# A change to a kernel

A Trainium2 kernel in Tile. Each change is traced through the code before it is run; then its result is given, and at the end why.

## The inputs

From the reference program:

~~~python
D_MODEL = 1024
BATCH = 1
SEQ = 1024
DEPTH = 2
DEC_BATCH = 1
DEC_SEQ = 64
PAST_LEN = 2048
CHUNK = 64
N_A = DEPTH // 2
N_B = DEPTH - N_A
EPS = 1e-6
D_INNER = 2 * D_MODEL
SSM_HEAD_DIM = 64
SSM_HEADS = D_INNER // SSM_HEAD_DIM
SSM_GROUPS = 4
HEADS_PER_GROUP = SSM_HEADS // SSM_GROUPS
SSM_STATE = 128
CONV_W = 4
CONV_DIM = D_INNER + 2 * SSM_GROUPS * SSM_STATE
IN_PROJ = D_INNER + CONV_DIM + SSM_HEADS
ATT_HEAD_DIM = 64
ATT_HEADS = D_MODEL // ATT_HEAD_DIM
ATT_DIM = ATT_HEADS * ATT_HEAD_DIM
BAND_CHUNKS = 8
BAND_PAST = BAND_CHUNKS * CHUNK
REL_CLIP = 256
FFN_HIDDEN = ((8 * D_MODEL + 3 * 256 - 1) // (3 * 256)) * 256
kernel_name = 'hybrid_ssd_chunkband_stream_step'
_drawn_inputs = setup_inputs
def setup_inputs(seed: int = 0) -> dict:
    key = jax.random.key(seed)
    ks = jax.random.split(key, 24)
    f32 = jnp.float32
    def nrm(k, shape, scale):
        return scale * jax.random.normal(k, shape, f32)
    cache_rows = min(BAND_PAST, PAST_LEN)
    dt0 = jnp.exp(jax.random.uniform(ks[10], (N_A, SSM_HEADS), f32, math.log(1e-3), math.log(1e-1)))
    dt_bias = dt0 + jnp.log(-jnp.expm1(-dt0))
    A_log = jnp.log(jax.random.uniform(ks[11], (N_A, SSM_HEADS), f32, 1.0, 16.0))
    return {
        'x_prompt': nrm(ks[0], (BATCH, SEQ, D_MODEL), 1.0),
        'x_sample': nrm(ks[1], (DEC_BATCH, DEC_SEQ, D_MODEL), 1.0),
        'state_ssm': nrm(ks[2], (N_A, DEC_BATCH, SSM_HEADS, SSM_HEAD_DIM, SSM_STATE), 0.5),
        'state_conv': nrm(ks[3], (N_A, DEC_BATCH, CONV_W - 1, CONV_DIM), 1.0),
        'cache_k': nrm(ks[4], (DEC_BATCH, cache_rows, ATT_HEADS, ATT_HEAD_DIM), 1.0),
        'cache_v': nrm(ks[5], (DEC_BATCH, cache_rows, ATT_HEADS, ATT_HEAD_DIM), 1.0),
        'norm_w': 1.0 + nrm(ks[6], (DEPTH, 4, D_MODEL), 0.05),
        'ssm_w_in': nrm(ks[7], (N_A, D_MODEL, IN_PROJ), D_MODEL ** -0.5),
        'ssm_conv_w': nrm(ks[8], (N_A, CONV_W, CONV_DIM), CONV_W ** -0.5),
        'ssm_conv_b': nrm(ks[9], (N_A, CONV_DIM), 0.02),
        'ssm_dt_bias': dt_bias,
        'ssm_A_log': A_log,
        'ssm_D': 1.0 + nrm(ks[12], (N_A, SSM_HEADS), 0.1),
        'ssm_norm_w': 1.0 + nrm(ks[13], (N_A, D_INNER), 0.05),
        'ssm_w_out': nrm(ks[14], (N_A, D_INNER, D_MODEL), D_INNER ** -0.5),
        'kv_norm_w': 1.0 + nrm(ks[15], (D_MODEL,), 0.05),
        'w_kv': nrm(ks[16], (D_MODEL, 2 * ATT_DIM), D_MODEL ** -0.5),
        'attn_w_q': nrm(ks[17], (N_B, D_MODEL, ATT_DIM), D_MODEL ** -0.5),
        'attn_rel_bias': nrm(ks[18], (N_B, ATT_HEADS, 2 * REL_CLIP + 1), 0.3),
        'attn_w_o': nrm(ks[19], (N_B, ATT_DIM, D_MODEL), ATT_DIM ** -0.5),
        'ffn_w_in': nrm(ks[20], (DEPTH, D_MODEL, 2 * FFN_HIDDEN), D_MODEL ** -0.5),
        'ffn_w_out': nrm(ks[21], (DEPTH, FFN_HIDDEN, D_MODEL), FFN_HIDDEN ** -0.5),
    }
def setup_inputs(seed=0):
    import zlib
    import numpy as np
    out = dict(_drawn_inputs(seed))
    spreads = {}
    factors = {}
    for name, (base, spread) in spreads.items():
        noise = np.random.default_rng([zlib.crc32(name.encode()), seed]).standard_normal(out[name].shape)
        drawn = base * np.exp(spread * noise) if base else spread * noise
        out[name] = __import__('jax').numpy.asarray(drawn.astype(out[name].dtype))
    for name, factor in factors.items():
        out[name] = (out[name] * factor).astype(out[name].dtype)
    return out
~~~

## The kernel

This version passes the check below. Parts that the changes do not touch are left out, as marked.

~~~python
from contextlib import ExitStack
import concourse.bass as bass
import concourse.tile as tile
from concourse import mybir
from concourse.masks import make_identity
from concourse._compat import with_exitstack
F32 = mybir.dt.float32
F32R = mybir.dt.float32r
I32 = mybir.dt.int32
AF = mybir.ActivationFunctionType
ALU = mybir.AluOpType
PSUM = bass.MemoryType.PSUM
DRAM = bass.MemoryType.DRAM
P = 128
D = 1024
KD = D // P
TP = 1024
TS = 64
T = TP + TS
SL = [(0, 384), (384, 384), (768, 320)]
NSL = len(SL)
QS = [(0, 256), (256, 256), (512, 288), (800, 288)]
BO, BN = (0, 512), (512, 576)
# ... lines 24 to 26 left out
XT = 16
NG = 4
FT = 22
AH = 16
WIN = 640
PAST = 512
EPS = 1e-6
AT = mybir.DependencyInfo(mybir.DependencyClass.Sync, mybir.DependencyReason.DATA)
GAP_A, GAP_B = 1.8, 1.2
RB_WAIT = 4.8
CHW = ((13.1, 8.8, 18.0), (7.5, 6.0, 20.5)), ((9.0, 5.2, 15.0), (10.5, 8.0, 21.0))
AT_W1, AT_W2 = 6.0, 2.5
# ... lines 39 to 57 stand in the diff
LP = (
    0.9999999952872192, -0.49999902422775894, 0.33329962416592135, -0.24954133655590638, 0.19675939255794184,
    -0.15305592567202259, 0.1060365487830191, -0.05695953421233773, 0.01985146233978301, -0.003244025172564292,
)
MMR = 2360.0
C_NW = 0
C_KVW = 64
# ... lines 65 to 69 left out
def nwc(layer, i):
    return C_NW + (layer * 4 + i) * 8
class Stream:
# ... lines 73 to 75 left out
    def spawn(self, gen, delay=0.0):
        self.tasks.append([self.t + delay, None, gen])
    def _step(self, task):
        try:
            got = next(task[2])
# ... lines 81 to 87 left out
    def pump(self):
        moved = True
        while moved:
            moved = False
            for task in list(self.tasks):
                if task[0] <= self.t and (task[1] is None or task[1]()):
                    self._step(task)
                    moved = True
    def run(self, cost):
        self.t += cost
        self.pump()
    def wait_for(self, cond):
        for _ in range(4000):
            if cond():
                return
            self.t += 0.25
            self.pump()
        raise RuntimeError("side tasks are stuck")
    def flush(self):
        self.wait_for(lambda: not self.tasks)
class Ring:
    def __init__(self, pool, tag, bufs, shape, dtype=F32):
        self.pool, self.tag, self.bufs, self.shape, self.dtype = pool, tag, bufs, shape, dtype
        self.live = 0
    def free(self, n=1):
        return self.live + n <= self.bufs
    def get(self):
        assert self.free(), self.tag
        self.live += 1
        return self.pool.tile(self.shape, self.dtype, tag=self.tag, bufs=self.bufs, name=self.tag)
    def put(self, n=1):
        self.live -= n
        assert self.live >= 0, self.tag
# ... lines 121 to 125 left out
class Cells:
    def __init__(self, n, *rings):
        self.n, self.rings, self.cur = n, [[r, m] for r, m in rings], None
    def left(self):
        return self.cur["left"] if self.cur else 0
    def room(self, k):
        have = self.left()
        for r, m in self.rings:
            have += min(m, r.bufs - r.live) * (r.shape[1] // self.n)
        return have >= k
    def get(self):
        if not self.left():
            for rm in self.rings:
                r = rm[0]
                if rm[1] and r.free():
                    rm[1] -= 1
                    self.cur = dict(t=r.get(), ring=rm, left=r.shape[1] // self.n, live=0, all=r.shape[1] // self.n)
                    break
            else:
                raise AssertionError("no cell is free")
        c = self.cur
        i = c["all"] - c["left"]
        c["left"] -= 1
        c["live"] += 1
        return c["t"][:, i * self.n:(i + 1) * self.n], c
    def put(self, cell):
        c = cell[1]
        c["live"] -= 1
        if c["live"] == 0 and (c["left"] == 0 or c is self.cur):
            if c is self.cur:
                self.cur = None
            c["ring"][0].put()
            c["ring"][1] += 1
class Lent:
    def __init__(self, ring):
        self.ring, self.cap, self.live = ring, 0, 0
    def free(self):
        return self.live < self.cap and self.ring.free()
    def get(self):
        self.live += 1
        return self.ring.get()
    def put(self):
        self.live -= 1
        self.ring.put()
class Weights:
    def __init__(self, nc, raw, hl, half, tt):
        self.nc, self.raw, self.hl, self.half, self.tt = nc, raw, hl, half, tt
        self.tc, self.pri, self.nsc = None, 0, 0
        self.lq, self.sq, self.ready, self.eng = [], [], [], None
        self.raws, self.lent = [raw], None
        self.hx, self.used = Ring(None, "hx", 0, hl.shape, hl.dtype), []
    def plan(self, *items):
        for it in items:
            it = dict(it)
            it["raw"], it["of"] = [], []
            self.lq.append(it)
            self.sq.append(it)
# ... lines 183 to 200 left out
    def room(self):
        return self.hl.free() or self.hx.free()
# ... lines 203 to 213 left out
    def pair(self, it):
        r0, r1 = it["raw"]
        b11, b21, b12, b22 = r0[:, :512], r0[:, 512:], r1[:, :512], r1[:, 512:]
# ... lines 217 to 243 left out
        for key, src in (("ta", ta), ("tb", tb)):
# ... lines 245 to 254 left out
    def part(self, it, key, ring, v, eng=None, acc=None):
# ... lines 256 to 260 left out
        if it.get("acc"):
            acc = it["src"][0]
# ... lines 263 to 285 left out
    def get(self):
        self.advance()
        assert self.ready, "no room for the next weights"
        return self.ready.pop(0)
    def put(self, half=False):
        (self.half if half else self.used.pop(0)).put()
        self.advance()
P1, P2, P3, P4, P5, P6, P7 = range(7)
# ... lines 294 to 302 left out
):
    nc = tc.nc
    V, A, G, PE = nc.vector, nc.scalar, nc.gpsimd, nc.tensor
    ctx.enter_context(tc.manual_schedule(engines={mybir.EngineType.PE}))
    st = Stream()
    def pool(es, name, bufs=1, **kw):
        return es.enter_context(tc.tile_pool(reuse_waits="tile", name=name, bufs=bufs, **kw))
    cp = pool(ctx, "cp")
    dr = ctx.enter_context(tc.tile_pool(name="dr", bufs=1, space=DRAM))
# ... lines 312 to 324 left out
    A.activation(ones[:, 0:1], ones[:, 0:1], AF.Square)
    idle = pax.tile([P, 512], F32, tag="ax", name="idle")
    for _ in range(17):
        PE.matmul(idle[:, :P], ones, ones, start=True, stop=True)
    rst = cp.tile([P, NCH, NG], F32, name="rst")
    x1d = dr.tile([P, KD, T], F32, name="x1d")
    x2d = dr.tile([P, KD, T], F32, name="x2d")
    x3d = dr.tile([P, KD, T], F32, name="x3d")
    yd_ = dr.tile([P, XT, T], F32, name="yscr")
# ... lines 334 to 339 stand in the diff
    RX = Ring(None, "rx", 0, [P, 1024])
    W = Weights(
        nc, Ring(wp, "raw", RAWB, [P, 1024]), Ring(wp, "hl", HLB, [P, 2, 1024], F32R),
        Ring(None, "half", 0, [P, 2, 512], F32R), Ring(None, "tt", 0, [P, 1024]),
    )
    W.tc, W.lent = tc, Lent(RX)
    W.raws.append(W.lent)
    UC = Cells(384, (R, 99))
    def v4(t, n):
        return t[:, :4 * n].rearrange("p (k n) -> p k n", k=4)
    def rr(ap):
        return ap.bitcast(F32R)
    def col(c):
        return pcs[:, c:c + 1]
    side = [None]
    def ax(name):
        if side[0] and name in ("nst", "nbp"):
            return side[0].tile([P, 512], F32, tag="yy", name=name)
        return pax.tile([P, 512], F32, tag="ax", name=name)
    def mm(name):
        return pmm.tile([P, 512], F32, tag="mm", name=name)
    kvw = pcs[:, C_KVW:C_KVW + 8]
    qw = pcs[:, nwc(1, 0):nwc(1, 0) + 8]
    def passes(ps, w, rhs, ks, n, parts=2, first=True, last=True):
        h, v = w["w"]
        nk = len(ks)
        cut = (nk + parts - 1) // parts
        for i, (kw, k) in enumerate(ks):
            h_, l_ = h[:, kw * P:(kw + 1) * P], v[:, kw * P:(kw + 1) * P]
            xh, xl = rhs(k)
# ... lines 370 to 376 left out
        ps_ = mm("mm") if pl is None else pl.tile([P, 512], F32, tag="mm", name="mmx")
# ... lines 378 to 380 left out
    def ssum_start(n):
        t = nsb.tile([P, 384], F32, tag="ssum", bufs=3, name="ssum")
        if n % P:
            G.memset(t[:, n:], 0.0)
        return t
    def add_sq(ssum, src, n, first, eng=None):
        if first:
            A.activation(ssum[:, :n], src, AF.Square)
        else:
            q = nsb.tile([P, 384], F32, tag="sq", bufs=2, name="sq")
            A.activation(q[:, :n], src, AF.Square)
            (eng or G).tensor_tensor(ssum[:, :n], ssum[:, :n], q[:, :n], op=ALU.add)
    def rstd(ssum, inv, r, nb, more=None):
# ... lines 394 to 419 left out
    def bcast(r, a, n, rb=None):
# ... lines 421 to 423 left out
        if rb is None:
            rb = nsb.tile([P, 384], F32, tag="rb", bufs=1, name="rb")
        A.activation(rb[:, :n], bp[:, a:a + n], AF.Copy, scale=RL)
        return rb[:, :n]
    def rb_steps(ssum, n, out, wait=None, rb=None, more=None):
        nb = (n + P - 1) // P
        nr = nss.tile([P, 4], F32, tag="nr", bufs=2, name="nr")
        rstd(ssum, 1.0 / D, nr[:, :nb], nb, more)
        yield 0.3, wait or RB_WAIT
        with tc.high_priority(HIP):
            out.append(bcast(nr, 0, n, rb))
        yield 0.35, 0
    def apply_split(src, rb, wcol, n, dh, dl, eng=0):
# ... lines 437 to 473 left out
    stage = [None]
# ... lines 475 to 495 left out
    def project(qs, uq, y, src, after=None, early=None, pl=None, begun=None):
        ss = {}
# ... lines 498 to 537 left out
    with ExitStack() as es:
        pyy = es.enter_context(tc.tile_pool(reuse_waits="tile", name="pyy", bufs=4, space=PSUM))
        sb1 = es.enter_context(tc.tile_pool(reuse_waits="tile", name="sb1", bufs=1))
        sb2 = es.enter_context(tc.tile_pool(reuse_waits="tile", name="sb2", bufs=2))
# ... lines 542 to 564 left out
        def table_task():
# ... lines 566 to 589 left out
            with tc.high_priority(HIP):
                for s, (o, n) in enumerate(SL):
                    ps = pyy.tile([P, 512], F32, tag="yy", name="acT")
                    for i in range(3):
                        c = 3 * s + i
                        L = CHL[c]
# ... lines 596 to 680 left out
        def ssd_out():
            banks = []
            for j, s, xsT, CT, MT, ea, xd, hs in held:
                yp = pyy.tile([P, 512], F32, tag="yy", name="yp")
                banks.append([yp])
                for i in range(3):
                    L = CHL[3 * s + i]
# ... lines 688 to 692 left out
            for bk, (j, s, xsT, CT, MT, ea, xd, hs) in zip(banks, held):
                yo = pyy.tile([P, 512], F32, tag="yy", name="yo")
                bk.append(yo)
                for i in range(3):
                    L = CHL[3 * s + i]
# ... lines 698 to 707 left out
        def ssd_task(j, s):
# ... lines 709 to 728 left out
            tc.add_manual_dep(x.ins, last.ins.name, AT, reason="one table load")
# ... lines 730 to 831 left out
        stage[0] = lambda: sb2.tile([P, 390], F32, tag="craw", bufs=4, name="yt")
        xss, done = [], []
# ... lines 834 to 872 left out
        def start_norm(s, wait):
# ... lines 874 to 879 left out
            yield 0, wait
# ... lines 881 to 891 left out
        first = [("B", 0), ("C", 0), ("x", 0)]
# ... lines 893 to 895 left out
        def scale_dt(s):
            st.wait_for(lambda: s in done)
# ... lines 898 to 917 left out
                ps = mm("mm") if i else pl.tile([P, 512], F32, tag=tg, name="mmp")
# ... lines 919 to 931 left out
        side[0] = pyy
# ... lines 933 to 956 left out
        st.wait_for(lambda: 0 in uy[0] and R.free(4))
# ... lines 958 to 960 left out
        st.wait_for(lambda: so["D"] == 3 * XT and len(rst_done) == NG * NSL)
        side[0] = None
    class Ops:
        def __init__(self, b, layer):
            self.layer, self.b, self.n, self.hl, self.rings, self.y = layer, b, BN[b] // 2, {}, {}, {}
            self.plain = {}
    OPI = dict(a11=0, s2=1, a12=2, s3=5, s1=3, a22=6, s4=4)
    def op_build(ops, done, when=lambda: True):
# ... lines 969 to 985 left out
        def split(nm_, keep=False):
            if nm_ == "a21":
                yield 0, 0, lambda: R.free(2)
                got = [(R.get(), R) for _ in range(2)]
            else:
                yield 0, 0, lambda: some(2)
                got = [take(*rings) for _ in range(2)]
            h, l_ = (rr(v4(t, n)) for t, _ in got)
# ... lines 994 to 1029 left out
    def chain(layer, q, y, ss, cw, xsrc, xout, cpre, done):
# ... lines 1031 to 1034 left out
        got = [take(*rings) for _ in range(2)]
# ... lines 1036 to 1041 left out
        with tc.high_priority(CHP[layer][q // 2]):
            for h in range(2):
                for m in range(4):
                    ym = y[h][:, m, :]
                    V.scalar_tensor_tensor(ym, ym, col(cw + 4 * h + m), out[0], op0=ALU.mult, op1=ALU.mult)
                V.tensor_tensor(y[h], y[h], xr[h], op=ALU.add)
                A.activation(xr[h], y[h], AF.Square)
                nc.sync.dma_start(xout[:, 4 * h:4 * h + 4, o:o + n], y[h])
# ... lines 1050 to 1052 left out
        for _, r in got:
            r.put()
        yield 0, w_pre
        out = []
        yield from rb_steps(s2, n, out, w_rb)
        for m in range(KD):
            ym = y[m // 4][:, m % 4, :]
            with tc.high_priority(CHP[layer][q // 2]):
                V.scalar_tensor_tensor(ym, ym, col(cpre + m), out[0], op0=ALU.mult, op1=ALU.mult)
# ... lines 1062 to 1076 stand in the diff
        for t_, i, q in [(t_, i, q) for t_ in ts for i, q in (((0, 0), (1, 0), (0, 1), (1, 1)) if first else ((0, 0), (0, 1), (1, 0), (1, 1)))]:
            if (t_, i) not in ws:
                ws[t_, i] = W.get()
# ... lines 1080 to 1086 stand in the diff
                    A.activation(x, ps[:, :n], AF.Silu)
# ... lines 1088 to 1104 stand in the diff
            for k in range(4):
                wh, wl = h[:, c0 + k * P:c0 + (k + 1) * P], v[:, c0 + k * P:c0 + (k + 1) * P]
                PE.matmul(ps, wh, ah[:, k, :], start=(k == 0), stop=False)
                PE.matmul(ps, wh, al[:, k, :], start=False, stop=False)
                PE.matmul(ps, wl, ah[:, k, :], start=False, stop=(k == 3))
                if k == 1:
                    st.run(6 * n / MMR)
            st.t += 6 * n / MMR
            if b in ends:
                for r in ops[b].rings[i]:
                    r.put()
            with tc.high_priority(HIP):
                if p_ == P1:
                    x["p1"] = t_new("p1")
                    A.copy(x["p1"], ps)
                elif p_ == P6:
                    x["u2"] = t_new("u2")
                    V.tensor_tensor(x["u2"], ps, x["p1"], op=ALU.add)
                elif p_ == P2:
                    V.tensor_tensor(x["p1"], ps, x["p1"], op=ALU.add)
                    A.activation(x["p1"], x["p1"], AF.Silu)
                elif p_ == P7:
                    x["u3"] = t_new("u3")
                    V.tensor_tensor(x["u3"], ps, x["u2"], op=ALU.add)
                elif p_ == P5:
                    x["c22"] = t_new("c22")
                    V.tensor_tensor(x["c22"], ps, x["u3"], op=ALU.add)
                    V.tensor_tensor(x["u2"], ps, x["u2"], op=ALU.add)
                elif p_ == P4:
# ... lines 1134 to 1187 stand in the diff
                        for m in ms:
                            xps[m] = mm("xp") if m > 3 else px.tile([P, 512], F32, tag="mm", name="xp")
                            PE.matmul(xps[m][:, :n], ident, xs[m][0], start=True, stop=False)
                    got = next(steps)
                    hold(range(4))
                    yield got
# ... lines 1194 to 1200 stand in the diff
                            A.copy(ym, xps[m][:, :n])
                        else:
                            V.tensor_tensor(ym, ym, xs[m][0], op=ALU.add)
# ... lines 1204 to 1250 stand in the diff
                for ts in PGS:
                    if ts == PGS[1]:
                        W.hx.bufs = 0
# ... lines 1254 to 1315 stand in the diff
            if rb_out is None:
                st.flush()
    def start_ssd(ops, px, after, dn):
        st.wait_for(lambda: RX.free(4))
        for q in range(2):
            ops[0].y[q] = [v4(RX.get(), QS[q][1]) for _ in range(2)]
        project((0, 1), uy[1], ops[0].y, ya, lambda q, ss: after(q, ops[0].y[q], ss), pl=px)
        st.spawn(op_build(ops[0], dn, lambda: 3 in uy[1]))
        st.wait_for(lambda: 2 in uy[0] and R.free(4))
        for q in (2, 3):
            ops[1].y[q] = [v4(R.get(), QS[q][1]) for _ in range(2)]
        project((2, 3), uy[0], ops[1].y, None, pl=px)
        project((2, 3), uy[1], ops[1].y, ops[1].y, lambda q, ss: after(q, ops[1].y[q], ss), pl=px)
        st.spawn(op_build(ops[1], dn))
# ... lines 1330 to 1345 left out
    done = done2
    uo, part_o = {}, {}
    with ExitStack() as es:
        psS = es.enter_context(tc.tile_pool(reuse_waits="tile", name="psS", bufs=2, space=PSUM))
        sb2 = es.enter_context(tc.tile_pool(reuse_waits="tile", name="sba2", bufs=2))
# ... lines 1351 to 1380 left out
        def evk(j):
            d = kqv[j]
            def f(s, p_):
                n = SL[s][1]
                st.wait_for(lambda: ("rb", s) in done)
# ... lines 1386 to 1397 left out
                if s:
                    a_, b_, c_ = (128, 384, 0) if s == 1 else (0, 320, 256)
                    nc.sync.dma_start(kT_o[j * P:(j + 1) * P, c_:c_ + b_ - a_], kf[:, a_:b_])
            return f
        def evq(j):
            def f(s, p_):
                n = SL[s][1]
                Q = [[sb2.tile([P, 384], F32R, tag=f"Q{x}{e}", bufs=2, name=f"Q{x}{e}") for x in "hl"] for e in range(2)]
# ... lines 1406 to 1418 left out
                for i in range(3):
                    st.spawn(att_task(j, 3 * s + i), 5.0 + 0.1 * i)
            return f
        v_done = []
        def v_task(j, s, vt):
            Vn = kqv[j]["V"][s] = sb2.tile([P, 3, P], F32, tag="Vn", bufs=KBUF, name="Vn")
            pt = ax("vtp")
            for i in range(3):
                PE.transpose(pt[:, i * P:(i + 1) * P], vt[:, i * P:(i + 1) * P], ident)
            V.tensor_copy(Vn, pt[:, :3 * P].rearrange("p (a b) -> p a b", b=P))
            yield 0.33, 0
            v_done.append((j, s))
        def evv(j):
            def f(s, p_):
                o, n = SL[s]
                vt = sb2.tile([P, 384], F32, tag="kqv", bufs=2, name="vt")
                with tc.high_priority(HIP):
                    V.tensor_tensor(vt[:, :n], p_[:, :n], rba[s][:, :n], op=ALU.mult)
                if s == 1:
                    nc.sync.dma_start(vT_o[j * P:(j + 1) * P, 0:256], vt[:, 128:384])
                if s == 2:
                    G.memset(vt[:, n:], 0.0)
                    nc.sync.dma_start(vT_o[j * P:(j + 1) * P, 256:576], vt[:, :320])
                st.spawn(v_task(j, s, vt), 3.0 if j else 5.0)
            return f
        state = dict(score=(0, -1), out=(0, -1))
        def att_task(j, b):
# ... lines 1446 to 1451 left out
            L = CHL[b]
            if b < 8:
                k0 = max(0, b - 4)
# ... lines 1455 to 1457 left out
            else:
                k0, w_, half = 0, WIN, 512
# ... lines 1460 to 1512 left out
        def values(blocks):
            cost = 0
            while blocks:
                j, s, i, L, nkt, w_, k0, PTs = blocks.pop(0)
# ... lines 1517 to 1519 left out
                po = pos["po"]
# ... lines 1521 to 1549 left out
        def build_o():
            for q, (o, n) in enumerate(QS):
                got = []
                of = ((0,), (0, 1), (1, 2), (2,))[q]
                for kh in range(2):
                    nk = 4 - (kh and q < 2)
                    yield 0, 0, lambda: R.free(3) and all((j, s) in att_done for j in range(4 * kh, 4 * kh + nk) for s in of)
                    f, h, l_ = v4(R.get(), n), rr(v4(R.get(), n)), rr(v4(R.get(), n))
# ... lines 1558 to 1562 left out
                if nk == 3:
                    part_o[q] = got
                    yield 0, 0, lambda: all((7, s) in att_done for s in of)
                    for s in of:
                        a, b = max(o, SL[s][0]), min(o + n, SL[s][0] + SL[s][1])
                        src = last_o[s][:, a - SL[s][0]:b - SL[s][0]]
# ... lines 1569 to 1579 left out
        for s in range(2):
            st.wait_for(lambda: s in done)
# ... lines 1582 to 1587 left out
        st.wait_for(lambda: 2 in done)
        yY.close()
        for nm_, bf in (("sb1", 1), ("sb3", 3)):
            late[nm_] = es.enter_context(tc.tile_pool(reuse_waits="tile", name="sba" + nm_, bufs=bf))
# ... lines 1592 to 1601 left out
        st.wait_for(lambda: ("rb", 2) in done)
        for ps, e in zip(kv2, (evk, evv)):
# ... lines 1604 to 1643 left out
        st.wait_for(lambda: 0 in part_o and R.free(2))
        y0 = [v4(R.get(), QS[0][1]) for _ in range(2)]
# ... lines 1646 to 1672 left out
    yY = ExitStack()
    def start_att(ops, px, after, dn):
        st.wait_for(lambda: RX.free(4))
# ... lines 1676 to 1683 left out
        st.wait_for(lambda: 2 in uo and R.free(4))
# ... lines 1685 to 1727 left out
    d["w_f2"] = np.stack([_tiles(w) for w in i["ffn_w_out"]])
# ... lines 1729 to 1764 left out
~~~

## The check

Each version is built for the chip and then run in the instruction-level simulator with its race detector on. The run must end, and the outputs must be finite and agree with the reference within bounds. A version can fail by a data race, a semaphore race, a deadlock, NaN or inf, wrong values, a read of memory that it has not written, or a refusal by the build. The simulator fills memory that was never written with NaN and refuses most reads of bytes that still belong to an earlier tile. Tile gives a tile its slot at its first write; tiles of one tag take their slots in the order in which the code first writes them, while other ready work may be reordered; a deadlock over slots is found when the kernel is built.

## Change 1, to the kernel above

~~~diff
--- before.py
+++ after.py
@@ -39,19 +39,25 @@
 SSD_GAP, SSD_D = 4.4, 8.0
 ST_W, ST_RB = (6.5, 22.0, 22.0), (6.0, 1.0, 1.0)
 TB_W, TB_V = 1.0, 10.0
-ES = 0.5, 0.5, 0.0
+ES = 0.5, 0.5, 0.4, 0.0
 OS = 1.9, 1.4
-EP_W, ER_W, EQ_W = (9.4, 9.4, 2.2), (8.9, 8.9, 3.3), (11.0, 11.0)
+EP_W, ER_W, EQ_W = (4.0, 9.4, 2.0, 2.2), (8.9, 8.9, 5.0, 3.3), (11.0, 4.0)
 HIP = 3000
 BYP = 0, 0, 800, 800
 CHP, OPP = ((300, 1500), (1500, 1500)), ((0, 1200), (1200, 1200))
-LDP, ENP, ATP = 1500, (0, 0, 1500), 1000
+LDP, ENP, ATP = 1500, (0, 0, 0, 1500), 1000
 RWP = 3000, 0, 0
 KBUF = 5
 RAWB, HLB, SGB = 2, 3, 5
 NR, NRX = 16, 13
 PGS = (0,), (1,), (2,), (3,), (4,), (5,)
 NB0 = 6
+HF = FT // 2
+ORD = [i + HF * e for i in range(HF) for e in range(2)]
+KORD = [*range(6, HF), *range(NB0 // 2, 6), *range(NB0 // 2)]
+SUM_W, SUM_LD, SUM_OP, SUM_GAP, SUM_H, SUM_P, SUM_C = 4.0, 12.0, 0.5, 9.0, 6.0, 2.0, 256
+FO, SO = (0, 800), (256, 512)
+WCH = ((6, 5), (0, 6))
 BIG, TOP = 1e30, 3e38
 NACC = 3
 RL, RP = 0.274060676, (-5.145514965, 10.804858208, -11.997578621, 8.987062454)
@@ -334,6 +340,8 @@
     ac_ = dr.tile([HEADS, NCH * P], F32, name="ascr")
     od_ = dr.tile([P, KD, T], F32, name="oscr")
     hd_ = [dr.tile([P, FT, T], F32, name=f"hscr{i}") for i in range(2)]
+    hsm_ = [dr.tile([P, 4, HF, T // 2], F32, name=f"hsum{i}") for i in range(2)]
+    wsm_ = [dr.tile([P, 4, 4, HF * P], F32, name=f"wsum{i}") for i in range(2)]
     xTv = xT.rearrange("(t p) n -> p t n", p=P)
     yTv = yT_o.rearrange("(t p) n -> p t n", p=P)
     R = Ring(rp, "r", NR, [P, 1152])
@@ -1062,15 +1070,23 @@
         done.append(q)
     def ffn_plan(layer):
         w1, w2 = w_f1[layer], w_f2[layer]
-        W.plan(*[dict(src=[w1[i]], acc=t_ < NACC or t_ == NB0 - 1) for t_ in range(NB0) for i in (t_, FT + t_)])
+        W.plan(*[dict(src=[w1[i]], acc=t_ < NACC or t_ == NB0 - 1) for t_ in range(NB0) for i in (ORD[t_], FT + ORD[t_])])
         for t_ in [*range(NB0, FT), *range(NB0)]:
-            W.plan(dict(src=[w1[t_], w1[FT + t_]], pacc=t_ in (NB0, NB0 + 1)))
-        for s in range(NSL):
-            for m in range(KD):
-                for k0, nk in KCH:
-                    W.plan(dict(src=[w2[m][:, k0 * P:(k0 + nk) * P]], n=nk * P))
-    KCH = ((0, 8), (8, 8), (16, 6))
-    def plain_pairs(ts, ops, hd, px, tmp):
+            W.plan(dict(src=[w1[ORD[t_]], w1[FT + ORD[t_]]], pacc=t_ in (NB0, NB0 + 1)))
+        for p_, x, y, _ in PROD2:
+            for g in range(4):
+                for k0, nk in WCH:
+                    if y is None:
+                        src = w2[2 * g + x[1]][:, (x[0] * HF + k0) * P:(x[0] * HF + k0 + nk) * P]
+                    else:
+                        src = wsm_[layer][:, y, g, k0 * P:(k0 + nk) * P]
+                    W.plan(dict(src=[src], n=nk * P))
+    PROD2 = [
+        (P1, (0, 0), None, (0, 1)), (P6, None, 0, (0, 1)), (P2, (1, 0), None, (0, 1)), (P7, None, 3, (0, 1)), (P5, None, 2, (0, 1)),
+        (P4, None, 1, (0,)), (P3, (1, 1), None, (0,)), (P4, None, 1, (1,)), (P3, (1, 1), None, (1,)),
+    ]
+    ACT2 = {P1: (0, 0), P6: 2, P2: (1, 0), P7: 0, P5: 1, P4: (1, 1), P3: 3}
+    def plain_pairs(ts, ops, px, tmp, put):
         n = ops.n
         first = ts == PGS[0]
         xs, ws = {}, {}
@@ -1080,7 +1096,7 @@
             st.wait_for(lambda: all(a_ in ops.plain for a_ in (f"a{q + 1}1", f"a{q + 1}2")))
             uq = ops.plain[f"a{q + 1}1"] + ops.plain[f"a{q + 1}2"]
             if i == 0:
-                xs[t_, q] = tmp.tile([P, n], F32, tag=("p1", "u3")[q] + f"{t_ % 2}", name="x")
+                xs[t_, q] = tmp.tile([P, n], F32, tag=(("u3", "c22"), ("p1", "u2"))[t_ // 2 % 2][q] + f"{t_ % 2}", name="x")
             x = xs[t_, q]
             def gate(ps):
                 with tc.high_priority(HIP):
@@ -1088,17 +1104,20 @@
             def mult(ps):
                 with tc.high_priority(HIP):
                     V.tensor_tensor(x, ps[:, :n], x, op=ALU.mult)
-                nc.sync.dma_start(hd[:, t_, q * n:(q + 1) * n], x)
+                put(0, t_, q, x, SUM_P)
             unit(ws[t_, i], uq, n, mult if i else gate, pl=px)
             if q:
                 W.put()
-    def run_pair(t_, pr, bs, ends, ops, hd, px, tmp, apart=False):
+    def run_pair(t_, pr, bs, ends, ops, px, tmp, ey, put, apart=False):
         tb = {b: {} for b in bs}
         for (p_, key, c0, i), b in [(x, b) for b in bs for x in PRODS] if apart else [(x, b) for x in PRODS for b in bs]:
             h, v = pr[key]
             n, x = ops[b].n, tb[b]
             def t_new(tag):
-                return tmp.tile([P, n], F32, tag=f"{tag}{b if len(bs) > 1 else t_ % 2}", name=tag)
+                if tag in ("p1", "u2"):
+                    return tmp.tile([P, n], F32, tag=f"{tag}{b if len(bs) > 1 else t_ % 2}", name=tag)
+                e = b if len(bs) > 1 else t_ // 2 % 2
+                return (tmp if t_ % 2 else ey).tile([P, n], F32, tag=f"{tag}{e}", name=tag)
             st.wait_for(lambda: i in ops[b].hl)
             ah, al = ops[b].hl[i]
             ps = (px.tile([P, 512], F32, tag="mm", name="px") if p_ != P1 else mm("px"))[:, :n]
@@ -1134,54 +1153,114 @@
                     V.tensor_tensor(x["u3"], ps, x["u3"], op=ALU.add)
                     A.activation(x["u3"], x["u3"], AF.Silu)
                     G.tensor_tensor(x["u3"], x["u3"], x["c22"], op=ALU.mult)
-                    nc.sync.dma_start(hd[:, t_, BO[b] + n:BO[b] + 2 * n], x["u3"])
+                    put(b, t_, 1 - b, x["u3"], SUM_H)
                 else:
                     V.tensor_tensor(x["u2"], ps, x["u2"], op=ALU.add)
                     G.tensor_tensor(x["c22"], x["p1"], x["u2"], op=ALU.mult)
-                    nc.sync.dma_start(hd[:, t_, BO[b]:BO[b] + n], x["c22"])
+                    put(b, t_, b, x["c22"], SUM_H)
             st.pump()
             if p_ in (P2, P7, P4, P3) and b == bs[-1]:
                 W.put(p_ == P3)
     yY = ExitStack()
     def back(layer, start, cpost, xsrc, xmid, cpre, cpost2, xout, rb_out, done2):
         hd = hd_[layer]
-        dn, ops, phase, hid = [], [Ops(0, layer), Ops(1, layer)], [0], [{}, {}, {}]
+        dn, ops, phase, hid = [], [Ops(0, layer), Ops(1, layer)], [0], {}
         with ExitStack() as es:
             px = pool(es, f"px{layer}", 4, space=PSUM)
             RX.pool, RX.bufs = pool(es, f"rx{layer}"), NRX
-            sgp = pool(es, f"sg{layer}")
-            stage[0] = lambda: sgp.tile([P, 384], F32, tag="sg", bufs=SGB, name="sg")
+            hsm, wsm = hsm_[layer], wsm_[layer]
+            kept, summed = {}, set()
+            SUB, ADD = ALU.subtract, ALU.add
+            def sum_weights(get):
+                w2 = w_f2[layer]
+                while jobs:
+                    g, c = jobs.pop(0)
+                    n = min(SUM_C, HF * P - c)
+                    z = get()[:, :, :n]
+                    with tc.high_priority(LDP):
+                        for e in range(2):
+                            src = w2[2 * g + e].rearrange("p (h k) -> p h k", h=2)
+                            nc.sync.dma_start(z[:, 2 * e:2 * e + 2, :], src[:, :, c:c + n])
+                    yield 0, SUM_LD
+                    b11, b21, b12, b22 = (z[:, i, :] for i in range(4))
+                    for to, x, y, op in ((b22, b22, b12, SUB), (b12, b12, b11, SUB), (b11, b22, b11, ADD), (b21, b21, b11, SUB)):
+                        V.tensor_tensor(to, x, y, op=op)
+                        yield 0, SUM_OP
+                    nc.sync.dma_start(wsm[:, :, g, c:c + n], z)
+                    w_ready.append((g, c))
+                    yield 0, SUM_GAP
+            def lent_sums():
+                yield 0, 0, lambda: len(ops[1].hl) == len(OPI) and R.free()
+                r = R.get()[:, :4 * SUM_C].rearrange("p (e n) -> p e n", e=4)
+                yield from sum_weights(lambda: r)
+                R.put()
+            jobs = [(g, c) for g in range(4) for c in range(0, HF * P, SUM_C)]
+            w_ready, box = [], []
+            def put_hid(b, t_, second, x, wait):
+                n, i = ops[b].n, t_ // 2
+                if t_ % 2 or not second:
+                    o = (SO if second else FO)[b]
+                    nc.sync.dma_start(hd[:, ORD[t_], o:o + n], x)
+                got = kept.setdefault((b, i), {})
+                got[t_ % 2, second] = x
+                if (t_ % 2, 1 - second) in got:
+                    st.spawn((sum_two if t_ % 2 else sum_one)(b, i, got), wait)
+            def sum_one(b, i, got):
+                n = ops[b].n
+                e = (b if i >= NB0 // 2 else i % 2) if box else 0
+                y0 = got["y0"] = (box[0] if e else tmp_[0]).tile([P, n], F32, tag=f"y0{e}", name="y0")
+                V.tensor_tensor(y0, got[0, 0], got[0, 1], op=SUB)
+                nc.sync.dma_start(hsm[:, 0, i, BO[b] // 2:BO[b] // 2 + n], y0)
+                yield 0, 0
+            def sum_two(b, i, got):
+                a11, a21, a12, a22, y0 = got[0, 0], got[0, 1], got[1, 0], got[1, 1], got["y0"]
+                for j, to, x, y, op in ((1, a21, a21, a22, ADD), (2, y0, a22, y0, SUB), (3, a11, a12, y0, SUB)):
+                    V.tensor_tensor(to, x, y, op=op)
+                    nc.sync.dma_start(hsm[:, j, i, BO[b] // 2:BO[b] // 2 + ops[b].n], to)
+                    yield 0, SUM_OP
+                summed.add((b, i))
+            tmp_ = []
             def loader():
-                for s, (o, n) in enumerate(SL):
-                    yield 0, 0, lambda: phase[0] > (s > 0)
-                    cells = Cells(n, *(((RX, 99), (R, 8)), ((R, 9), (RX, 99)), ((RX, 99), (R, 3)))[s])
-                    for k in range(FT):
-                        yield 0, 0, lambda: cells.room(2)
-                        c = cells.get(), cells.get()
-                        h_, l_ = rr(c[0][0]), rr(c[1][0])
-                        t_ = stage[0]()[:, :n]
-                        with tc.high_priority(LDP):
-                            nc.sync.dma_start(t_, hd[:, k, o:o + n])
-                            A.copy(h_, t_)
-                            V.tensor_tensor(l_, t_, h_, op=ALU.subtract)
-                        hid[s][k] = h_, l_, c, cells
-            def end_load(s):
-                o, n = SL[s]
-                xc = Cells(n, (R, 99)) if s == 2 else Cells(n, (RX, 99), (R, 99))
-                yield 0, EP_W[s] if s < 2 else 0, lambda: xc.room(KD)
+                first = Cells(BN[0] // 2, (RX, 99), (R, 99)), Cells(BN[1] // 2, (R, 99), (RX, 99))
+                last = Cells(BN[1] // 2, (RX, 99), (R, 3))
+                for j, (p_, _, _, bs) in enumerate(PROD2):
+                    yield 0, 0, lambda: phase[0] > (j > 0)
+                    y = ACT2[p_]
+                    for b in bs:
+                        cells, n = last if j == len(PROD2) - 1 else first[b], ops[b].n
+                        for i in KORD:
+                            yield 0, 0, lambda: cells.room(2) and (j == 0 or (b, i) in summed)
+                            if isinstance(y, int):
+                                src = hsm[:, y, i, BO[b] // 2:BO[b] // 2 + n]
+                            else:
+                                o = (SO if y[1] else FO)[b]
+                                src = hd[:, i + HF * y[0], o:o + n]
+                            load_hid(cells, src, hid, (p_, b, i))
+            def load_hid(cells, src, to, key):
+                c = cells.get(), cells.get()
+                h_, l_ = c[0][0], c[1][0]
+                with tc.high_priority(LDP):
+                    nc.sync.dma_start(l_, src)
+                    A.copy(rr(h_), l_)
+                    V.tensor_tensor(rr(l_), l_, rr(h_), op=ALU.subtract)
+                to[key] = rr(h_), rr(l_), c, cells
+            def end_load(q):
+                o, n = QS[q]
+                xc = Cells(n, (R, 99)) if q > 1 else Cells(n, (RX, 99), (R, 99))
+                yield 0, EP_W[q] if q < 3 else 0, lambda: xc.room(KD)
                 xs = [xc.get() for _ in range(KD)]
                 for m in range(KD):
                     nc.sync.dma_start(xs[m][0], xmid[:, m, o:o + n])
-                xss[s] = xs, xc
-            def end(s, y, ss, more=None):
-                o, n = SL[s]
-                if s not in xss:
-                    yield from end_load(s)
-                xs, xc = xss.pop(s)
+                xss[q] = xs, xc
+            def end(q, y, ss, more=None):
+                o, n = QS[q]
+                if q not in xss:
+                    yield from end_load(q)
+                xs, xc = xss.pop(q)
                 out = []
-                if s == 2 and more is None:
-                    yield 0, EP_W[2]
-                steps = rb_steps(ss, n, out, ER_W[s], more=more)
+                if q == 3 and more is None:
+                    yield 0, EP_W[3]
+                steps = rb_steps(ss, n, out, ER_W[q], more=more)
                 if more is not None:
                     xps = {}
                     def hold(ms):
@@ -1194,7 +1273,7 @@
                     yield next(steps)
                     hold((4, 5))
                     for m in range(KD):
-                        ym = y[:, m, :n]
+                        ym = y[:, m, :]
                         V.scalar_tensor_tensor(ym, ym, col(cpost2 + m), out[0], op0=ALU.mult, op1=ALU.mult)
                         if m in xps:
                             PE.matmul(xps[m][:, :n], ident, ym, start=False, stop=True)
@@ -1204,47 +1283,53 @@
                         nc.sync.dma_start(xout[:, m, o:o + n], ym)
                     for c in xs:
                         xc.put(c)
-                    yr.put()
                     return
                 yield from steps
                 for m in range(KD):
-                    ym = y[:, m, :n]
-                    with tc.high_priority(ENP[s]):
+                    ym = y[:, m, :]
+                    with tc.high_priority(ENP[q]):
                         V.scalar_tensor_tensor(ym, ym, col(cpost2 + m), out[0], op0=ALU.mult, op1=ALU.mult)
                         V.tensor_tensor(ym, ym, xs[m][0], op=ALU.add)
                         if m % 2:
-                            nc.sync.dma_start(xout[:, m - 1:m + 1, o:o + n], y[:, m - 1:m + 1, :n])
-                    yield 0, ES[s]
+                            nc.sync.dma_start(xout[:, m - 1:m + 1, o:o + n], y[:, m - 1:m + 1, :])
+                    yield 0, ES[q]
                 for c in xs:
                     xc.put(c)
-                if rb_out is None:
-                    yr.put()
-                    return
-                yield 0, 0, lambda: UC.room(2 * KD)
+                ended.append(q)
+            def end_slice(s):
+                o, n = SL[s]
+                yield 0, 0, lambda: all(q in ended for q in ((0, 1), (1, 2), (2,))[s])
+                yield 0, 0, lambda: UC.room(2 * KD) and (s < 2 or 3 in ended)
                 u_slice(s)
                 tot = ssum_start(n)
-                for m in range(KD):
-                    uh, ul = u[s][m]
-                    with tc.high_priority(ENP[s]):
-                        A.copy(uh, y[:, m, :n])
-                        V.tensor_tensor(ul, y[:, m, :n], uh, op=ALU.subtract)
-                        if m % 4 == 3:
-                            A.activation(y[:, m - 3:m + 1, :n], y[:, m - 3:m + 1, :n], AF.Square)
-                    yield 0, ES[s]
-                with tc.high_priority(ENP[s]):
-                    V.tensor_tensor(y[:, 0:4, :n], y[:, 0:4, :n], y[:, 4:8, :n], op=ALU.add)
-                    V.tensor_tensor(y[:, 0:2, :n], y[:, 0:2, :n], y[:, 2:4, :n], op=ALU.add)
-                    V.tensor_tensor(tot[:, :n], y[:, 0, :n], y[:, 1, :n], op=ALU.add)
+                for q in ((0, 1), (1, 2), (2, 3))[s]:
+                    a, b = max(o, QS[q][0]), min(o + n, sum(QS[q]))
+                    y, c = yq[q][:, :, a - QS[q][0]:b - QS[q][0]], slice(a - o, b - o)
+                    pri = ENP[s + (s == 2)]
+                    for m in range(KD):
+                        uh, ul = u[s][m]
+                        with tc.high_priority(pri):
+                            A.copy(uh[:, c], y[:, m, :])
+                            V.tensor_tensor(ul[:, c], y[:, m, :], uh[:, c], op=ALU.subtract)
+                            if m % 4 == 3:
+                                A.activation(y[:, m - 3:m + 1, :], y[:, m - 3:m + 1, :], AF.Square)
+                        yield 0, ES[s + (s == 2)]
+                    with tc.high_priority(pri):
+                        V.tensor_tensor(y[:, 0:4, :], y[:, 0:4, :], y[:, 4:8, :], op=ALU.add)
+                        V.tensor_tensor(y[:, 0:2, :], y[:, 0:2, :], y[:, 2:4, :], op=ALU.add)
+                        V.tensor_tensor(tot[:, c], y[:, 0, :], y[:, 1, :], op=ALU.add)
                 done2.append(s)
-                yr.put()
                 yield (0, EQ_W[s]) if s < 2 else (0, 0, lambda: "k2" in done2)
-                yield from rb_steps(tot, n, [], ER_W[s], rb_out[s])
+                yield from rb_steps(tot, n, [], ER_W[s + (s > 0)], rb_out[s])
                 done2.append(("rb", s))
             with ExitStack() as e2:
                 tmp = pool(e2, f"tm{layer}")
+                tmp_.append(tmp)
                 e3 = ExitStack()
                 W.hx.pool, W.hx.bufs = pool(e3, f"hx{layer}"), 2
                 shift(W.hx.pool)
+                sgp = pool(e3, f"sg{layer}")
+                stage[0] = lambda: sgp.tile([P, 384], F32, tag="sg", bufs=SGB, name="sg")
                 W.advance()
                 ops[0].yring, ops[1].yring = RX, R
                 start(ops, px, lambda q, y, ss: st.spawn(chain(layer, q, y, ss, cpost, xsrc, xmid, cpre, dn)), dn)
@@ -1254,62 +1339,107 @@
                     elif ts == PGS[-1]:
                         assert W.hx.live == 0
                         e3.close()
+                        ey = pool(e2, f"ey{layer}")
                         W.tt.pool, W.tt.bufs = pool(e2, f"tt{layer}"), 2
                         shift(W.tt.pool)
                         W.half.pool, W.half.bufs = W.tt.pool, 2
+                        box.append(ey)
+                        zp = pool(e2, f"z{layer}")
+                        st.spawn(sum_weights(lambda: zp.tile([P, 4, SUM_C], F32, tag="z", bufs=1, name="z")), SUM_W)
+                        st.spawn(lent_sums())
                         W.pri = HIP
                         W.advance()
-                    plain_pairs(ts, ops[0], hd, px, tmp)
+                    plain_pairs(ts, ops[0], px, tmp, put_hid)
                 for r in ops[0].rings["a21"]:
                     r.put()
                 for t_, bs, ends in [(t_, (0, 1), (0,) if t_ == FT - 1 else ()) for t_ in range(NB0, FT)] + [(t_, (1,), (1,) if t_ == NB0 - 1 else ()) for t_ in range(NB0)]:
-                    run_pair(t_, W.get(), bs, ends, ops, hd, px, tmp, t_ == NB0)
+                    run_pair(t_, W.get(), bs, ends, ops, px, tmp, ey, put_hid, t_ == NB0)
                     W.pri = 0
                     if t_ == FT - 1:
                         phase[0] = 1
                         W.lent.cap = 2
                         st.spawn(loader())
                 W.tt.bufs = W.half.bufs = 0
+                st.wait_for(lambda: len(summed) == 2 * HF)
+                assert len(w_ready) == 24
             phase[0], W.lent.cap = 2, 1
             W.pri = LDP
-            xss, more = {}, None
-            yr = Ring(pool(yY, f"yY{layer}", side="right"), "y", 2, [P, KD, 384])
-            for s, (o, n) in enumerate(SL):
-                ss = ssum_start(n)
-                st.wait_for(yr.free)
-                y = yr.get()
-                for m in range(KD):
-                    if s == NSL - 1 and m == KD - 1:
-                        W.lent.cap = 0
-                    ps = px.tile([P, 512], F32, tag="mm", name="po")
-                    for k0, nk in KCH:
+            xss, ended = {}, []
+            yp = pool(yY, f"yY{layer}", side="right")
+            yq = [yp.tile([P, KD, n], F32, tag=f"y{q}", name="y") for q, (_, n) in enumerate(QS)]
+            ssq = [yp.tile([P, n], F32, tag=f"q{q}", name="ssq") for q, (_, n) in enumerate(QS[:2])]
+            ssq += [ssum_start(n) for _, n in QS[2:]]
+            more = [None]
+            def gate2(p_, g, ps, b):
+                n, q0, q1 = ops[b].n, (0, 3)[b], (1, 2)[b]
+                y0, y1 = yq[q0], yq[q1]
+                a, b_, c, d = y0[:, 2 * g, :], y0[:, 2 * g + 1, :], y1[:, 2 * g, :], y1[:, 2 * g + 1, :]
+                def add(to, x):
+                    V.tensor_tensor(to, ps[:, :n], x, op=ALU.add)
+                with tc.high_priority(HIP):
+                    if p_ == P1:
+                        A.copy(a, ps[:, :n])
+                    elif p_ == P6:
+                        add(b_, a)
+                    elif p_ == P2:
+                        add(a, a)
+                    elif p_ == P7:
+                        add(c, b_)
+                    elif p_ == P5:
+                        add(d, c)
+                        add(b_, b_)
+                    elif p_ == P4:
+                        add(c, c)
+                    else:
+                        add(b_, b_)
+                if p_ == P2:
+                    add_sq(ssq[q0], a, n, g == 0)
+                elif p_ == P5:
+                    add_sq(ssq[q1], d, n, g == 0)
+                elif p_ == P4:
+                    add_sq(ssq[q1], c, n, False)
+                elif p_ == P3 and b and g == 3 and rb_out is None:
+                    more[0] = ssum_start(n)
+                    A.activation(more[0][:, :n], b_, AF.Square)
+                elif p_ == P3:
+                    add_sq(ssq[q0], b_, n, False)
+            for p_, _, _, bs in PROD2:
+                for g in range(4):
+                    if bs == (1,) and p_ == P3:
+                        if g == 3:
+                            W.lent.cap = 0
+                        elif g == 1 and rb_out is None:
+                            st.spawn(end_load(3))
+                    pss = {b: px.tile([P, 512], F32, tag="mm", name="po") for b in bs}
+                    for k0, nk in WCH:
                         w = W.get()
                         h, v = w["w"]
-                        for k in range(k0, k0 + nk):
-                            st.wait_for(lambda: k in hid[s])
-                            xh, xl, c, cells = hid[s][k]
-                            a = (k - k0) * P
-                            wh, wl = h[:, a:a + P], v[:, a:a + P]
-                            PE.matmul(ps[:, :n], wh, xh, start=(k == 0), stop=False)
-                            PE.matmul(ps[:, :n], wh, xl, start=False, stop=False)
-                            PE.matmul(ps[:, :n], wl, xh, start=False, stop=(k == FT - 1))
-                            if m == KD - 1:
-                                for c_ in c:
-                                    cells.put(c_)
-                            st.run(3 * n / MMR)
+                        ks = [i for i in KORD if k0 <= i < k0 + nk]
+                        for b in bs:
+                            n = ops[b].n
+                            ps = pss[b][:, :n]
+                            for i in ks:
+                                st.wait_for(lambda: (p_, b, i) in hid)
+                                xh, xl, c, cells = hid[p_, b, i]
+                                a = (i - k0) * P
+                                wh, wl = h[:, a:a + P], v[:, a:a + P]
+                                PE.matmul(ps, wh, xh, start=(k0 > 0 and i == ks[0]), stop=False)
+                                PE.matmul(ps, wh, xl, start=False, stop=False)
+                                PE.matmul(ps, wl, xh, start=False, stop=(k0 == 0 and i == ks[-1]))
+                                if g == 3:
+                                    for c_ in c:
+                                        cells.put(c_)
+                                st.run(3 * n / MMR)
+                            if k0 == 0:
+                                gate2(p_, g, pss[b], b)
                         W.put()
-                    if m == KD - 1 and s == NSL - 1 and rb_out is None:
-                        more = ssum_start(n)
-                        A.activation(more[:, :n], ps[:, :n], AF.Square)
-                        V.tensor_copy(y[:, m, :n], ps[:, :n])
-                    else:
-                        with tc.high_priority(HIP):
-                            A.copy(y[:, m, :n], ps[:, :n])
-                        add_sq(ss, y[:, m, :n], n, m == 0)
-                    if m == 3 and s == NSL - 1 and rb_out is None:
-                        st.spawn(end_load(s))
-                    st.pump()
-                st.spawn(end(s, y, ss, more))
+                        st.pump()
+                if len(bs) == 1:
+                    q = ((1, 2) if p_ == P4 else (0, 3))[bs[0]]
+                    st.spawn(end(q, yq[q], ssq[q], more[0]))
+                    if p_ == P3 and rb_out is not None:
+                        for s in ((0,), (1, 2))[bs[0]]:
+                            st.spawn(end_slice(s))
             W.pri = 0
             assert RX.live == 0
             RX.bufs = 0
~~~

### Trace

1. Hunks, in order.
- Constants: ES, EP_W, ER_W and ENP get four entries. HF = 11, ORD interleaves tiles i and i+11, KORD = 6..10, 3..5, 0..2, FO = (0, 800), SO = (256, 512), WCH = ((6,5),(0,6)), SUM_C = 256.
- DRAM tiles `hsm_` [P,4,11,544] and `wsm_` [P,4,4,1408].
- `ffn_plan`: w1 in ORD order; w2 items come from PROD2, reading `w2` or `wsm_`.
- `plain_pairs`: x tags u3/c22 or p1/u2; the store moves to `put`.
- `run_pair`: u3 and c22 come from `tmp` (odd t_) or `ey` (even t_); block 1 swaps first and second.
- `back`: `sum_weights`, `lent_sums`, `put_hid`, `sum_one`, `sum_two`, a new `loader`, `load_hid`, `end` by QS, `end_slice`.
- `sgp` moves into `e3`; new pools `ey`, `z`; `yq`, `ssq`, `gate2` and the new matmul loop on `px`.

2. Weight sums. In `z`, index 2e+h holds w2[2g+e], half h, so b11 = (k0,m0), b21 = (k1,m0), b12 = (k0,m1), b22 = (k1,m1). In place: z3 = B22−B12, z2 = B12−B11 (T1), z0 = B22−B12+B11 (T2), z1 = B21−T2 = −T4. T3 = z3. PROD2 takes P6 with y=0 (T2), P7 with 3 (T3), P5 with 2 (T1), P4 with 1 (−T4), P1 with B11, P2 with (1,0) = B21, P3 with (1,1) = B22. The weights match the Winograd form.

3. Activation sums. y0 = a11−a21 = S3 goes to slot 0. Slot 1 = a21+a22 = S1. Slot 2 = a22−S3 = S1−a11 = S2. Slot 3 = a12−S2 = S4, written into a11's tile, whose raw value was already stored (`t_ % 2 or not second`). ACT2 gives P1 a11, P6 S2, P2 (1,0) = a12, P7 S3, P5 S1, P4 (1,1) = a22, P3 S4. The raw a21 (even t_, second) is not stored, and no ACT2 entry is (0,1). No unwritten `hd` region is loaded.

4. `gate2`. a = P1; b_ = P1+P6 = U2; a += P2 gives C11; c = U2+P7 = U3; d = U3+P5 = C22; b_ = U2+P5 = U4; c += P4' with P4' = −A22·T4, giving C21; b_ += P3 gives C12. The order P1, P6, P2, P7, P5, P4, P3 reads each value before it is overwritten. `ssq[q0]` starts at P2 g=0 and `ssq[q1]` at P5 g=0, and each collects 8 tiles, or 7 plus `more` for q=3.

5. Column maps. Block 0: first at 0, second at 256, n=256, q0=0, q1=1. Block 1: n=288; `put(b, t_, 1 - b, u3)` makes u3, the columns 800.., first (FO=800, q0=3), and c22 second (SO=512, q1=2). QS[3] = (800,288), QS[2] = (512,288). `hsm` columns: 0..256 and 256..544. All agree. `end` fires q=1 at P4 b0, 0 at P3 b0, 2 at P4 b1, 3 at P3 b1. `more[0]` is set only in the last product, so only q=3 gets it.

6. PSUM flags. Chunk (6,5): ks = 6..10, start at i=6. Chunk (0,6): ks = 3,4,5,0,1,2, k0=0 so no start, stop at i=2. Each b has its own `px` tile, so one `first_mm` clears only its own bank. Two live tiles of 4 bufs. `a = (i-k0)*P` is at most 640 within n=768.

7. Job count. range(0,1408,256) gives 6 values, the last n=128; 4×6 = 24, equal to the assert. Timing: about 12+2+9 = 23 units a job, two workers, 12 jobs each, about 280 units. The pairs cost 16×7×12×544/2360 ≈ 310 plus 6×7×12×288/2360 ≈ 61. The assert is met on these figures. The first `wsm` read belongs to P6, plan item 9 of the w2 list; with RAWB 2, lent 2 and HLB 3, prefetch reaches it only after the pairs, after the jobs. The lines of `advance` are left out.

8. `box` and `ey`. `sum_one` for t_=0,2 runs with `box` empty, e=0, tag y00 in `tmp`, one buffer. For i=0 y0 is last read in `sum_two`, spawned 2.0 after the last put of t_=1. The next y00 is written 2.0 after the last put of t_=2, four units later, each 24×256/2360 = 2.6. Released in time. For i=2 (t_=4): e=0 whether `box` is filled or not. From i=3, e=b. In the tail, b=1, e = i%2.

9. Tags in `plain_pairs`. t_=0: u30, c220; t_=1: u31, c221; t_=2: p10, u20; t_=3: p11, u21; t_=4: u30, c220; t_=5: u31, c221. t_=4 reuses tiles whose `sum_two(0,0)` was traced during t_=2. Free by then.

10. First pair, t_=6, `apart`. It uses p10 and u20 (freed by `sum_two(0,1)`), u3/c22 in `ey`. `sum_two(0,2)` starts 2.0 after t_=5 ends and finishes within 3.5, while `sum_one(0,3)` on y00 comes after 7 products. At t_=7, `tmp` u30, c220, u31, c221 are all released.

11. Steady state. Even t_ tiles in `ey` are read by `sum_two`, spawned 6.0 after P3 of t_+1. t_+2 allocates u3 in `ey` at P7. The printed ladder has P1, P6, P2 before it, each 1.3+1.46 = 2.76 for both blocks. P7 b0 allocates at about 8.3+1.3 = 9.6 after the start. `sum_two` b0 runs from 6−1.46 to about 6; b1 from 6 to about 7.5. It closes with about 2 units of margin, if PRODS, which is left out, follows the ladder.

12. Tail, bs=(1,), 1.46 a product. t_=0 after t_=21: e=0, `ey` u30, held by (b0, t_=20). Its `sum_two` starts about 4.5 into t_=0. Steps of 0.5 run one per pump: pumps fall at 0.73 spacing, at 4.4, 5.1, 5.85. The u3 allocation at P7 is traced at t=5.85, before the pump there. Which tile is u3 for b=0? `put(b,t_,1-b,u3)` makes it second, a21. a21 is read and stored in step j=1, the first step. The start time is the put at t_=21 P3 b0 plus 6; P3 b1 adds 1.46, so 4.54. The first pump at or after it is 5.1, ahead of 5.85. c22 = a11 is written in step 3, at pumps 5.1, 5.85, 6.6, and the new c220 is allocated at P5, 7.3. It closes by one pump. t_=1 takes `tmp` u30, c220, long free. t_=2 has e=1, t_=4 e=0, two pairs later. y0 for the tail: i=0 y00, read last by (0,10) at 6.6, rewritten after t_=0 ends. Closed.

13. Loader. At phase 1 only j=0 runs. In KORD order it loads `hd` tiles 6..10, 3..5, 0..2. For b=1, tiles 0..2 are written at tail t_=0,2,4, with no `summed` guard when j==0. What holds the read back? `cells.room(2)` only. b0 needs 22 cells at 4 per RX tile: 6 tiles of the RX freed when ops[0] ends. b1 needs 16 cells at 4 per R tile (1152//288) or 3 per RX tile before reaching i=0. RX has 13 tiles, 2 lent to W: 6 go to b0, about 5 remain, 15 cells, 7 keys. R holds 14 operand tiles of block 1 plus one for `lent_sums`; one free R tile gives 4 more cells, and the tile returned by `lent_sums` gives 4 more. So 15+4 = 19 cells would reach 9 keys, which includes i=0. The loader's yields cost no time, so that load could be traced right after t_=21, before t_=0 writes `hd[:,0,800:1088]`. If W already holds both lent tiles and no R is spare, it stops at 7 keys. `spawn` does not pump, and the holders of R and RX at this point are in left-out lines, so the count cannot be fixed.

14. Operands. `load_hid` DMAs F32 into F32, no cast. `V.tensor_tensor(rr(l_), l_, rr(h_))` overlaps exactly, with both inputs at partition 0. `gate2` takes one PSUM input. `sgp` closes with `e3`; the new loader no longer calls `stage`. The SBUF total cannot be formed; `yq` plus `ssq` take 34816+2048 bytes against 24576 before.

15. Weighing. The algebra, indices, flags and tag reuse all close. The riskiest access is the j=0 load of `hd[:, 0..2, 800:1088]`, held only by `cells.room(2)`; the KORD order places these last so that space runs out first, though the margin is not provable from printed lines. No fault is certain. A pass is expected, with an unwritten read or lack of space as the alternatives.

Verdict before the run: it passes the check (chance of passing: 57 in 100).

### Result

The version produced NaN or inf.

~~~text
NonfiniteError: hscr0_114 has 36864 nan elements, 100%
~~~

## Trying a fix

Step 13 found it: 36864 is 128 × 288, one block 1 tile of `hscr0`, read at 800:1088 by `loader` before tail t_=0, 2 or 4 stores it. Only `j == 0` lacks a store guard; `kept` records each store, so it can supply one.

~~~diff
--- before.py
+++ after.py
@@ -1230,5 +1230,5 @@
                         cells, n = last if j == len(PROD2) - 1 else first[b], ops[b].n
                         for i in KORD:
-                            yield 0, 0, lambda: cells.room(2) and (j == 0 or (b, i) in summed)
+                            yield 0, 0, lambda: cells.room(2) and ((0, 0) in kept.get((b, i), {}) if j == 0 else (b, i) in summed)
                             if isinstance(y, int):
                                 src = hsm[:, y, i, BO[b] // 2:BO[b] // 2 + n]
~~~

`put_hid` traces the store at `FO[b]` before it sets `got[0, 0]`, so every load of the first product now follows its store, and later products still wait for `summed`. Block 0 is never held. Block 1 waits only for pairs that run anyway, so no cycle is visible. Risks are other users taking ring tiles during the wait, the unprinted SBUF total, and the unguarded `wsm_` prefetch, which on the printed buffer counts stays short of the ninth item. Chance of passing: 73 in 100.

The patched version read memory that it had not written, or went out of bounds.

~~~text
RuntimeError: Attempt to read data for sbuf tensor rbf_8382 (id: 970) accessed memory that's potentially conflicting with
  - hn_7602 (line 768, id: 894)
  - hn_7649 (line 768, id: 900)
  - hn_7652 (line 768, id: 901)
~~~

### A second try, on top of the first

The first fault is gone: no NaN in `hscr0` is reported, and a fault it hid shows. `rbf_8382` is read where bytes still belong to three `hn` tiles, so likely it is read before any write. `rbf` is likely the name behind `rba`, the `rb_out` of layer 0. Formerly slices 0 and 1 ended while slice 2 was multiplied. Now `end_slice(1)` is spawned after the last product, and `done2.append(s)` precedes `yield (0, EQ_W[s])`, the `ER_W` wait and the broadcast. The attention loop waits only for `s in done`; `evk` waits for `("rb", s)`, but `evv` multiplies by `rba[s]` with no printed wait. Each slice needs that wait before any reader. Placing it at the loop covers unprinted readers such as those possible in `evq`; `evv` gets it as well.

~~~diff
--- before.py
+++ after.py
@@ -1562,4 +1562,5 @@
             def f(s, p_):
                 o, n = SL[s]
+                st.wait_for(lambda: ("rb", s) in done)
                 vt = sb2.tile([P, 384], F32, tag="kqv", bufs=2, name="vt")
                 with tc.high_priority(HIP):
@@ -1709,5 +1710,5 @@
         wv, wk, wq = (W.get() for _ in range(3))
         for s in range(2):
-            st.wait_for(lambda: s in done)
+            st.wait_for(lambda: s in done and ("rb", s) in done)
             for w, e in ((wv, evv), (wk, evk), (wq, evq)):
                 units(w, 0, e, (s,))
~~~

After `s in done`, slices 0 and 1 need only two delays and `rb_steps`, so the new waits should end well inside the 4000 steps of `wait_for`. Slice 2 needs `"k2"`, but its existing wait already precedes `evk` and `evv`, so no new cycle arises there. The identity of `rbf` rests on unprinted lines; another reader outside the loop, or a later fault in layer 1, could still fail the run. Chance of passing: 56 in 100.

The patched version passed the check.

With the wait on `("rb", s)` the run ends clean, but nothing ran on a chip. That `rbf` is `rba` stays a guess at left-out lines. The first guard asks only for the store that each load reads. The second fault is cured with more order than the printed readers need: the loop wait also holds back projections that could start before the broadcast.

## Why change 1 failed

Step 13 and the first try had the first cause right. The rule comes from the code: a reader must be traced after its writer. The old loader loaded only `SL[0]`, columns 0 to 384, at phase 1, all stored by block 0 by then. Free cells order nothing. Had it run on a chip, P1 would have loaded stale HBM bytes and the outputs would have been wrong (not run).

The second fault falls under the same rule, for an SBUF tile that a side task fills. `done2.append(s)` says that slice s is split and summed; only `("rb", s)` says that its scale is traced. Before the change the two could be taken as one for slices 0 and 1, because later products gave their tasks time: slice 1 of 384 columns ran after slice 0, and slice 2 of 320 after slice 1. In the changed version `end_slice(1)` starts when no product is left, and that time is gone. Slice 0 is short of time as well: after `end(0)` and `end_slice(0)` are spawned only two products of block 1 remain, 2 × 4 × 11 × 3 × 288 / 2360, about 32 units, against about 45 units of printed delays up to `("rb", 0)`. The message does not say which slice was read. That `evv` was the reader is likely, not shown.

The trace in hindsight. Step 13 found the first fault: "no `summed` guard when j==0", and "that load could be traced right after t_=21, before t_=0 writes `hd[:,0,800:1088]`". It then left the point open on an unfixed cell count. Step 15 discounted it: "the KORD order places these last so that space runs out first". That assumed a buffer shortage orders a read after a write.

The tail runs 6 × 7 × 1.46, about 61 units, and tile 2 is written only at t_=4, so space had to stay short through most of the tail, not only at the spawn. By step 13's own count, 19 cells give 9 keys, one past the 8 safe ones. Step 3 closed with "No unwritten `hd` region is loaded". That checked which regions are ever stored, not when, and it was false for j=0, b=1.

The second fault was open to the same question. Step 5 gives the order in which `end` fires but does not follow `end_slice` on to `("rb", s)` and its readers. `evk` prints a wait for it and `evv` prints none. The patched version supplies that wait.

To carry over. When a change lets a side task load DRAM scratch while the loop that fills it is still being traced, check that each load's wait names the store of those bytes. A wait for free buffer space does not put the read after the write. When a change moves a side task later, check also that each reader of its results waits for the flag set after the write, not for an earlier flag.
